# A change to a kernel

A Trainium2 kernel in raw Bass. Each change is traced through the code before it is run; then its result is given, and at the end why.

## The inputs

From the reference program:

~~~python
D_MODEL = 1024
BATCH = 1
SEQ = 256
DEPTH = 2
N_MIXERS = 2
SSM_GROUP = 16
SSM_GROUPS = D_MODEL // SSM_GROUP
SSM_STATE = 64
ATTN_HEADS = 8
ATTN_HD = D_MODEL // ATTN_HEADS // 2
Q_BLOCK = 128
REL_BUCKETS = 32
REL_MAX_EXACT = REL_BUCKETS // 2
REL_MAX_DIST = 128
D_FF = 2816
N_EXPERTS = 8
TOP_K = 2
RMS_EPS = 1e-6
N_SSM_LAYERS = (DEPTH + 1) // 2
N_ATTN_LAYERS = DEPTH // 2
N_DENSE_LAYERS = (DEPTH + 1) // 2
N_MOE_LAYERS = DEPTH // 2
kernel_name = "hybrid_s5_diffattn_moe_trunk"
_drawn_inputs = setup_inputs
def setup_inputs(seed: int = 0) -> dict:
    key = jax.random.key(seed)
    ks = jax.random.split(key, 24)
    nrm = jax.random.normal
    D, G, P, C, F, E = D_MODEL, SSM_GROUPS, SSM_STATE, SSM_GROUP, D_FF, N_EXPERTS
    NA, NB, ND, NM = N_SSM_LAYERS, N_ATTN_LAYERS, N_DENSE_LAYERS, N_MOE_LAYERS
    a_im0 = jnp.pi * jnp.arange(P, dtype=jnp.float32)
    return {
        "x": nrm(ks[0], (BATCH, SEQ, D), jnp.float32),
        "norm_mix_g": 1.0 + 0.01 * nrm(ks[1], (DEPTH, D)),
        "norm_ffn_g": 1.0 + 0.01 * nrm(ks[2], (DEPTH, D)),
        "final_norm_g": 1.0 + 0.01 * nrm(ks[3], (D,)),
        "ssm_a_re": -0.5 + 0.01 * nrm(ks[4], (NA, G, P)),
        "ssm_a_im": a_im0 + 0.01 * nrm(ks[5], (NA, G, P)),
        "ssm_log_dt": jax.random.uniform(ks[6], (NA, G), minval=math.log(1e-3), maxval=math.log(1e-1)),
        "ssm_b_re": nrm(ks[7], (NA, G, P, C)) * (2 * C) ** -0.5,
        "ssm_b_im": nrm(ks[8], (NA, G, P, C)) * (2 * C) ** -0.5,
        "ssm_c_re": nrm(ks[9], (NA, G, C, P)) * (2 * P) ** -0.5,
        "ssm_c_im": nrm(ks[10], (NA, G, C, P)) * (2 * P) ** -0.5,
        "ssm_d": nrm(ks[11], (NA, D)),
        "ssm_w_glu": nrm(ks[12], (NA, D, 2 * D)) * D ** -0.5,
        "attn_w_qkv": nrm(ks[13], (NB, D, 3 * D)) * D ** -0.5,
        "attn_lambda_q1": 0.1 * nrm(ks[14], (NB, ATTN_HD)),
        "attn_lambda_k1": 0.1 * nrm(ks[15], (NB, ATTN_HD)),
        "attn_lambda_q2": 0.1 * nrm(ks[16], (NB, ATTN_HD)),
        "attn_lambda_k2": 0.1 * nrm(ks[17], (NB, ATTN_HD)),
        "attn_subln_g": 1.0 + 0.01 * nrm(ks[18], (NB, 2 * ATTN_HD)),
        "attn_w_o": nrm(ks[19], (NB, D, D)) * D ** -0.5,
        "rel_bias": 0.5 * nrm(ks[20], (REL_BUCKETS, ATTN_HEADS)),
        "ffn_w_gate_up": nrm(ks[21], (ND, D, 2 * F)) * D ** -0.5,
        "ffn_w_down": nrm(ks[22], (ND, F, D)) * F ** -0.5,
        "moe_router": nrm(jax.random.fold_in(ks[23], 0), (NM, D, E)) * D ** -0.5,
        "moe_w_gate_up": nrm(jax.random.fold_in(ks[23], 1), (NM, E, D, 2 * F)) * D ** -0.5,
        "moe_w_down": nrm(jax.random.fold_in(ks[23], 2), (NM, E, F, D)) * F ** -0.5,
    }
def setup_inputs(seed=0):
    import zlib
    import numpy as np
    out = dict(_drawn_inputs(seed))
    spreads = {}
    factors = {'norm_mix_g': 5.277,
     'final_norm_g': 36.128,
     'ssm_a_re': 64.0,
     'attn_lambda_q1': 5.042,
     'attn_subln_g': 27.02,
     'norm_ffn_g': 2.949}
    for name, (base, spread) in spreads.items():
        noise = np.random.default_rng([zlib.crc32(name.encode()), seed]).standard_normal(out[name].shape)
        drawn = base * np.exp(spread * noise) if base else spread * noise
        out[name] = __import__('jax').numpy.asarray(drawn.astype(out[name].dtype))
    for name, factor in factors.items():
        out[name] = (out[name] * factor).astype(out[name].dtype)
    return out
~~~

## The kernel

This version passes the check below. Parts that the changes do not touch are left out, as marked.

~~~python
import math
from contextlib import ExitStack
import concourse.bass as bass
from concourse import mybir
F32 = mybir.dt.float32
F32R = mybir.dt.float32r
I32 = mybir.dt.int32
U32 = mybir.dt.uint32
ALU = mybir.AluOpType
ACT = mybir.ActivationFunctionType
AX = mybir.AxisListType
P = 128
D = 1024
DC = D // P
SEQ = 256
TC = SEQ // P
EPS = 1e-6
BANK = 512
G = 64
C = 16
ST = 64
CH = P // C
NCH = SEQ // CH
# ... lines 24 to 29 stand in the diff
BUCKETS = 32
MAX_EXACT = BUCKETS // 2
MAX_DIST = 128
# ... lines 33 to 43 left out
PART_SLOTS = 6
# ... lines 45 to 49 left out
FIRST_FFN = 2 * GLU_BLOCKS
# ... lines 51 to 72 left out
def trunk(nc, x, norm_mix_g, norm_ffn_g, final_norm_g, ssm_a_re, ssm_a_im, ssm_log_dt, ssm_b_re,
# ... lines 74 to 77 left out
    with ctx:
        def sem(name):
            return ctx.enter_context(nc.semaphore(name))
        def sbuf_in(stack):
            return lambda name, shape, dt=F32: stack.enter_context(nc.sbuf_tensor(name, shape, dt))
        sb = sbuf_in(ctx)
        x_res = sb("x_res", [P, TC, D])
        ident = sb("ident", [P, P])
        ones = sb("ones", [P, P])
        upto = sb("upto", [P, P])
        slot_no = sb("slot_no", [P, P])
        gain_rows = sb("gain_rows", [3 * DC, P])
# ... lines 90 to 96 stand in the diff
        pT = sbuf_in(beside)("pT", [P, 2, 3 * P])
        beside.close()
        final_gain = sbuf_in(beside)("final_gain", [P, D])
        beside.close()
        hT_hi = sb("hT_hi", [P, DC, SEQ], F32R)
        hT_lo = sb("hT_lo", [P, DC, SEQ], F32R)
        raw = [None] * RAW_SLOTS
        EARLY = 2
        for r in range(EARLY):
# ... lines 106 to 139 stand in the diff
            raw[r] = sb(f"raw{r}", [P, TILE])
        hi = [sb(f"hi{k}", [P, PART], F32R) for k in range(PART_SLOTS)]
        lo = [sb(f"lo{k}", [P, PART], F32R) for k in range(PART_SLOTS)]
# ... lines 143 to 180 left out
        def bank(b, n=1):
            return ps[:, b * BANK:(b + n) * BANK]
        SCATTER_BANKS = (4, 5, 1, 3)
        rel_scratch = nc.dram_tensor("rel_scratch", [P, H * RELW], F32, kind="Internal")
        x32_in, xres_in = sem("x32_in"), sem("xres_in")
        prep_in, bc_in, b_in, c_in = sem("prep_in"), sem("bc_in"), sem("b_in"), sem("c_in")
        gain_in, const_in = sem("gain_in"), sem("const_in")
        raw_in = [sem(f"raw_in{r}") for r in range(RAW_SLOTS)]
        hi_ready, lo_wide, lo_down, part_used = (
            sem("hi_ready"), sem("lo_wide"), sem("lo_down"), sem("part_used"))
        pool_const, pool_step = sem("pool_const"), sem("pool_step")
        dve_step, act_step = sem("dve_step"), sem("act_step")
# ... lines 193 to 203 stand in the diff
        ms_ready, rms_ready, o_scaled = sem("ms_ready"), sem("rms_ready"), sem("o_scaled")
        sq_done, xn_ready, hT_ps = sem("sq_done"), sem("xn_ready"), sem("hT_ps")
        hT_gained, hi_sides, lo_sides = sem("hT_gained"), sem("hi_sides"), sem("lo_sides")
        silu_done, act_ready = sem("silu_done"), sem("act_ready")
        actT_ps, actT_hi_ready, actT_lo_ready = sem("actT_ps"), sem("actT_hi_ready"), sem("actT_lo_ready")
        ffn_add = sem("ffn_add")
        qkv_sb = sem("qkv_sb")
        table_in, rel_filled, rel_out, bias_in, lam_ready = (
            sem("table_in"), sem("rel_filled"), sem("rel_out"), sem("bias_in"), sem("lam_ready"))
        sc_ps, sc_sb, max_done, exp_done, probs_ready = (
            sem("sc_ps"), sem("sc_sb"), sem("max_done"), sem("exp_done"), sem("probs_ready"))
        pT_ps, pT_sb, o_ps, osq_done, o_sb = sem("pT_ps"), sem("pT_sb"), sem("o_ps"), sem("osq_done"), sem("o_sb")
        oT_ps, oT_gained, wo_add = sem("oT_ps"), sem("oT_gained"), sem("wo_add")
        router_in, logit_ps, top_diff, top_exp, sel_ready, cnt_ps, routed = (
            sem("router_in"), sem("logit_ps"), sem("top_diff"), sem("top_exp"), sem("sel_ready"),
            sem("cnt_ps"), sem("routed"))
        pick_ready, gate_pick_ready, gather_ps, xe_gained, xeT_hi_ready, xeT_lo_ready = (
            sem("pick_ready"), sem("gate_pick_ready"), sem("gather_ps"), sem("xe_gained"),
            sem("xeT_hi_ready"), sem("xeT_lo_ready"))
        pgT_ps, pgT_sb, ye_sb, scat_ps, scat_add = (
            sem("pgT_ps"), sem("pgT_sb"), sem("ye_sb"), sem("scat_ps"), sem("scat_add"))
        final_ready, out_done = sem("final_ready"), sem("out_done")
        CONSTS = 5
# ... lines 227 to 238 left out
        class Pass:
# ... lines 240 to 242 left out
            def add(self, per_pass, n):
# ... lines 244 to 272 left out
        def split_hi(act_e, at, p):
            r, fills, cols = at.raw(p)
            act_e.wait_ge(raw_in[r], fills * 32)
            if at is not Before or p >= PART_SLOTS:
                act_e.wait_ge(part_used, at.parts(p - PART_SLOTS + 1))
            nc.scalar.activation(hi[at.slot(p)][:, :], raw[r][:, cols], ACT.Copy).then_inc(hi_ready, 1)
# ... lines 279 to 285 left out
        def _(sp):
            sp.dma_start(a_raw[:, 0, :, :], ssm_a_re[0].rearrange("(h i) p -> i h p", h=2)).then_inc(prep_in, 16)
            sp.dma_start(a_raw[:, 1, :, :], ssm_a_im[0].rearrange("(h i) p -> i h p", h=2)).then_inc(prep_in, 16)
# ... lines 289 to 294 stand in the diff
                        "g c p -> (g c) p").rearrange("(k r) p -> r k p", r=P)).then_inc(c_in, 16)
            for r, src in enumerate((ssm_b_re, ssm_b_im)):
# ... lines 297 to 304 stand in the diff
            def tile_dst(r, down_tile, halves):
                if down_tile:
                    return raw[r][:, :].rearrange("p (fc n) -> p fc n", fc=2)
# ... lines 308 to 310 left out
            def load_tile(r, src, down_tile, halves):
                dst = tile_dst(r, down_tile, halves)
                for k in range(2):
                    if down_tile or not halves:
                        part = slice(k * dst.shape[1] // 2, (k + 1) * dst.shape[1] // 2)
                        sp.dma_start(dst[:, part, :], src[:, part, :]).then_inc(raw_in[r], 16)
                    else:
                        sp.dma_start(dst[:, :, k, :], src[:, :, k, :]).then_inc(raw_in[r], 16)
# ... lines 319 to 327 left out
            def load_static(n):
# ... lines 329 to 335 left out
                if n < FIRST_FFN:
                    src = halves_src(glu_w, D, n // 2, n % 2)
                elif n < FIRST_QKV:
                    src, down_tile = mixer_src(gu_w, lambda j: dn_w[j], n - FIRST_FFN)
                else:
                    w, m = (qkv_w, n - FIRST_QKV) if n < FIRST_WO else (wo_w, n - FIRST_WO)
                    src = w[:, 4 * (m % 2):4 * (m % 2) + 4, m // 2 * BANK:(m // 2 + 1) * BANK]
# ... lines 343 to 356 stand in the diff
            sp.dma_start(table[:, :, :], rel_bias.rearrange("b h -> (b h)").unsqueeze(0).to_broadcast(
                [P, BUCKETS * H])).then_inc(table_in, 16)
            for k, src in enumerate((attn_lambda_q1, attn_lambda_k1, attn_lambda_q2, attn_lambda_k2)):
                sp.dma_start(lam_in[:, k, :], src.to_broadcast([P, HD])).then_inc(table_in, 16)
# ... lines 361 to 376 left out
            def load_expert_tile(at, e, t):
# ... lines 378 to 384 left out
                src, down_tile = mixer_src(egu_w[bass.ds(e, 1)].rearrange("o p dc n -> (o p) dc n"),
# ... lines 386 to 408 left out
            sp.dma_start(final_gain[:, :], final_norm_g.unsqueeze(0).to_broadcast([P, D])).then_inc(const_in, 16)
# ... lines 410 to 414 left out
        def _(pool):
            n_step = [0]
            def step(ins):
                n_step[0] += 1
                ins.then_inc(pool_step, 1)
                pool.wait_ge(pool_step, n_step[0])
            step(pool.memset(ident[:, :], 0.0))
            pool.affine_select(out=ident[:, :], in_=ident[:, :], compare_op=ALU.not_equal, fill=1.0,
                               base=0, pattern=[[-1, P]], channel_multiplier=1).then_inc(pool_const, 1)
            step(pool.memset(ones[:, :], 1.0))
            pool.affine_select(out=upto[:, :], in_=ones[:, :], compare_op=ALU.is_ge, fill=0.0,
# ... lines 426 to 464 stand in the diff
            for b in range(BUCKETS):
                lo, hi = SEQ - edges[b + 1], SEQ - edges[b]
                ins = pool.tensor_copy(relrow[:, :, lo:hi], table[:, b, :].unsqueeze(2).to_broadcast([P, H, hi - lo]))
            ins.then_inc(rel_filled, 1)
            for n in range(2 * FIRST_FFN, 2 * FIRST_QKV):
                if Before.is_down(n):
# ... lines 471 to 484 left out
        def _(act_e):
            n_step = [0]
            def step(ins):
                n_step[0] += 1
                ins.then_inc(act_step, 1)
                act_e.wait_ge(act_step, n_step[0])
            def activation(*a, **k):
                return nc.scalar.activation(*a, **k)
            n_root = [0]
            def root(ms):
                n_root[0] += 1
                act_e.wait_ge(ms_ready, n_root[0])
                activation(ms, ms, ACT.Sqrt).then_inc(rms_ready, 1)
            act_e.wait_ge(prep_in, 48)
            activation(dt_[:, :], log_dt[:, :], ACT.Exp).then_inc(act_prep, 1)
            act_e.wait_ge(dve_prep, 1)
            activation(prep[:, 1, :], prep[:, 0, :], ACT.Exp).then_inc(act_prep, 1)
            activation(prep[:, 3, :], prep[:, 2, :], ACT.Sin, scale=0.5).then_inc(act_prep, 1)
            activation(prep[:, 4, :], prep[:, 2, :], ACT.Sin).then_inc(act_prep, 1)
            act_e.wait_ge(x32_in, 16)
            for s in range(CH):
                ins = activation(uT[0:NCH, 0:NCH, :].rearrange("p a b -> p (a b)"), x32[:, s, :], ACT.Square,
                                 accum_out=small[0:NCH, s:s + 1])
# ... lines 508 to 519 stand in the diff
                    activation(bt[:, :, :, :].rearrange("p r i s -> p (r i s)")[:, b * BANK:(b + 1) * BANK],
                               bank(b), ACT.Copy).then_inc(bt_sb, 1)
                act_e.wait_ge(xin_ps, q + 1)
                src = bank(4, 2).rearrange("p (r i v n) -> p r i v n", r=2, i=QP, v=2)
                for h in range(2):
                    part = slice(h * ST, (h + 1) * ST)
# ... lines 526 to 549 stand in the diff
            for n in range(GLU_BLOCKS):
                for p in range(4):
                    if p == 3:
                        act_e.wait_ge(part_used, 4 * n + 4)
                        for c in range(TC):
# ... lines 555 to 558 left out
            def squares(ready, value):
                for c in range(TC):
                    act_e.wait_ge(ready, value(c))
                    activation(xn[:, c, :], x_res[:, c, :], ACT.Square,
                               accum_out=small[:, 8 + c:9 + c]).then_inc(sq_done, 1)
                root(small[:, 8:8 + TC])
            n_hT = [0]
            def round_side(side, ps_banks, ready):
                for k in range(2):
                    act_e.wait_ge(ready[0], ready[1](k))
                    activation(side(k), ps_banks(k), ACT.Copy).then_inc(hi_sides, 1)
# ... lines 570 to 576 left out
            def mixer_pass(at, finish):
                for j in range(J + 1):
# ... lines 579 to 590 left out
                    if j < J:
                        for c in range(at.nb):
                            act_e.wait_ge(actT_ps, at.items(at.nb * j + c + 1))
                            activation(actT_hi[:, c, :], bank(2 + c)[:, 0:2 * P], ACT.Copy).then_inc(actT_hi_ready, 1)
# ... lines 595 to 601 left out
            for n in range(QKV_BLOCKS):
# ... lines 603 to 605 left out
                for m in range(4 if n < 4 else TC):
                    if n < 4:
                        o, src = (qT, kT)[n // 2][:, 4 * (n % 2) + m, :], bank(4 * (n % 2) + m)[:, 0:SEQ]
                    else:
                        o, src = v[:, m, (n - 4) * BANK:(n - 3) * BANK], bank(4 * (n % 2) + m)
# ... lines 611 to 672 left out
            for c in range(TC):
                act_e.wait_ge(scat_add, n_pass * (4 * E))
                activation(xn[:, c, :], x_res[:, c, :], ACT.Square,
                           accum_out=small[:, 8 + c:9 + c]).then_inc(sq_done, 1)
            root(small[:, 8:8 + TC])
        @block.vector
        def _(dve):
            n_step = [0]
            def step(ins):
                n_step[0] += 1
                ins.then_inc(dve_step, 1)
                dve.wait_ge(dve_step, n_step[0])
            tt, ts, stt = dve.tensor_tensor, dve.tensor_scalar, dve.scalar_tensor_tensor
            mul, add, sub = ALU.mult, ALU.add, ALU.subtract
            n_rms = [0]
            def inverse_mean(ms, width):
                step(ts(ms, ms, 1.0 / width, EPS, mul, add))
                dve.reciprocal(ms, ms).then_inc(ms_ready, 1)
                n_rms[0] += 1
                dve.wait_ge(rms_ready, n_rms[0])
            dve.wait_ge(prep_in, 48)
            dve.wait_ge(act_prep, 1)
# ... lines 695 to 711 left out
            tt(w(6), w(6), w(7), add).then_inc(dve_prep, 1)
            dve.wait_ge(dve_prep, 1)
            step(dve.reciprocal(w(6), w(6)))
            dve.wait_ge(act_prep, 4)
# ... lines 716 to 722 left out
            step(tt(w(10), w(10), w(12), add))
            step(tt(w(10), w(10), w(6), mul))
            step(tt(w(11), w(9), arf, mul))
# ... lines 726 to 734 stand in the diff
            for n in (1, 2, 4):
                lo, hi = slice(1, n + 1), slice(n + 1, 2 * n + 1)
                t = tmp_v[:, 0:n * PAIRS].rearrange("p (k i) -> p k i", k=n)
                by = lambda r: pw[:, r, n:n + 1, :].to_broadcast([P, n, PAIRS])
# ... lines 739 to 752 left out
            t = tmp_v[:, 0:PAIRS * C].rearrange("p (i c) -> p i c", i=PAIRS)
            step(tt(bb[:, 0, :, :], b_raw[:, 0, :, :], cf(0), mul))
            step(tt(t, b_raw[:, 1, :, :], cf(1), mul))
            step(tt(bb[:, 0, :, :], bb[:, 0, :, :], t, sub))
            step(tt(bb[:, 1, :, :], b_raw[:, 1, :, :], cf(0), mul))
# ... lines 758 to 789 stand in the diff
                dve.wait_ge(gk_re, q + 1)
            out_powers(0)
            out_powers(1)
            dve.memset(state[:, :, :, 0], 0.0)
            dve.wait_ge(xin_sb, 4 * ROUNDS)
            step(dve.tensor_copy(state[:, :, :, 1], xin[:, :, :, 0]))
            prod = tmp_v[:, 0:4 * PAIRS].rearrange("p (o r i) -> p o r i", o=2, r=2)
            for n in range(1, NCH - 1):
                s_n = state[:, :, :, n].unsqueeze(1).to_broadcast([P, 2, 2, PAIRS])
                step(tt(prod, carry[:, :, :, :], s_n, mul))
                step(tt(prod[:, :, 0, :], prod[:, :, 0, :], prod[:, :, 1, :], add))
                ins = tt(state[:, :, :, n + 1], prod[:, :, 0, :], xin[:, :, :, n], add)
# ... lines 802 to 827 stand in the diff
                split_lo(dve, Before, p)
            dve.wait_ge(xres_in, 16)
            for n in range(GLU_BLOCKS):
                for p in range(4):
                    if p == 3:
                        for c in range(TC):
# ... lines 834 to 836 left out
                            tt(x_res[:, c, n * FH:(n + 1) * FH], x_res[:, c, n * FH:(n + 1) * FH], gate[:, c, :],
                               add).then_inc(glu_add, 1)
# ... lines 839 to 841 left out
            def lo_of_side(o, full, rounded):
                n_side[0] += 1
                dve.wait_ge(hi_sides, n_side[0])
                tt(o, full, rounded.bitcast(F32), sub).then_inc(lo_sides, 1)
            def mixer_pass(at, between):
                for j in range(J + 1):
# ... lines 848 to 859 left out
                    if j < J:
                        for c in range(at.nb):
                            dve.wait_ge(actT_hi_ready, at.items(at.nb * j + c + 1))
                            tt(actT_lo[:, c, :], bank(2 + c)[:, 0:2 * P], actT_hi[:, c, :].bitcast(F32),
                               sub).then_inc(actT_lo_ready, 1)
                        between(j)
            def norm():
                k = n_norm[0]
                dve.wait_ge(sq_done, CH + TC * (k + 1))
                inverse_mean(small[:, 8:8 + TC], D)
                for c in range(TC):
                    ts(xn[:, c, :], x_res[:, c, :], small[:, 8 + c:9 + c], None, mul).then_inc(xn_ready, 1)
# ... lines 872 to 962 left out
            logit, top, first, second, sel, comb = (rt[:, :, k, :] for k in (0, 1, 5, 6, 7, 8))
# ... lines 964 to 993 left out
            def gathered(n):
                for k in range(2):
                    dve.wait_ge(gather_ps, 2 * n + (k - 1))
                    o = bank(6 + k).rearrange("p (dc s) -> p dc s", dc=4)
                    tt(o, o, gain[:, 2, 4 * k:4 * k + 4].unsqueeze(2).to_broadcast([P, 4, P]), mul).then_inc(xe_gained, 1)
                for k in range(2):
                    dve.wait_ge(xeT_hi_ready, 2 * n + (k - 1))
                    tt(xeT_lo[:, 4 * k:4 * k + 4, :], bank(6 + k).rearrange("p (dc s) -> p dc s", dc=4),
                       xeT_hi[:, 4 * k:4 * k + 4, :].bitcast(F32), sub).then_inc(xeT_lo_ready, 1)
            def expert(it):
# ... lines 1004 to 1011 left out
                for u, b in enumerate(SCATTER_BANKS):
# ... lines 1013 to 1015 left out
                    tt(o, o, bank(b), add).then_inc(scat_add, 1)
# ... lines 1017 to 1026 left out
            dve.wait_ge(sq_done, CH + TC * 4)
            inverse_mean(small[:, 8:8 + TC], D)
            for c in range(TC):
                stt(xn[:, c, :], x_res[:, c, :], small[:, 8 + c:9 + c], final_gain[:, :], mul, mul).then_inc(final_ready, 1)
        @block.tensor
        def _(pe):
            mm = pe.matmul
            def transpose(o, i, n=P):
                return pe.transpose(o, i, ident[0:n, 0:n])
            pe.wait_ge(pool_const, CONSTS)
            pe.wait_ge(c_in, 64)
            for r in range(2):
                for k in range(4):
                    ins = transpose(bank(4 + r)[:, k * P:(k + 1) * P], c_raw[:, r, k, :, :].rearrange("p h s -> p (h s)"))
# ... lines 1041 to 1048 stand in the diff
            for g in range(G):
                b, k = divmod(g, C)
                ins = transpose(bank(b)[:, k * NCH:(k + 1) * NCH], h32[:, g, :, :].rearrange("n s c -> n (s c)"), NCH)
                if k == C - 1:
                    ins.then_inc(u_ps, 1)
            for q in range(ROUNDS):
                pe.wait_ge(bp_re, q + 1)
                pe.wait_ge(bp_im, q + 1)
                for b in range(4):
                    if q == 0:
                        pe.wait_ge(u_sb, b + 1)
                    else:
# ... lines 1061 to 1067 stand in the diff
                    pe.wait_ge(act_prep, 6)
                else:
                    pe.wait_ge(xin_sb, 4 * q)
                for r in range(2):
                    for i in range(QP):
                        g = q * QP + i
                        at = (r * QP + i) * 2 * NCH
# ... lines 1075 to 1131 stand in the diff
                else:
                    pe.wait_ge(lo_wide, at.wide(p + 1))
                return hi[at.slot(p)], lo[at.slot(p)]
            def split_mm(o, left, right, first, last):
                mm(o, left[0], right[0], start=first, stop=False)
# ... lines 1137 to 1153 left out
            pe.wait_ge(lo_sides, 2 * ROUNDS)
# ... lines 1155 to 1214 left out
            def score_products(h):
# ... lines 1216 to 1219 left out
                for m in range(2):
                    part = slice(m * HD, (m + 1) * HD)
# ... lines 1222 to 1321 left out
~~~

## The check

Each version is built for the chip and then run in the instruction-level simulator with its race detector on. The run must end, and the outputs must be finite and agree with the reference within bounds. A version can fail by a data race, a semaphore race, a deadlock, NaN or inf, wrong values, a read of memory that it has not written, or a refusal by the build. The simulator fills memory that was never written with NaN and refuses most reads of bytes that still belong to an earlier tile.

## Change 1, to the kernel above

~~~diff
--- before.py
+++ after.py
@@ -24,6 +24,7 @@
 PAIRS = G // 2
 QP = 8
 ROUNDS = PAIRS // QP
+POOL_PAIRS = 5
 KP = CH + 1
 H = 8
 HD = 64
@@ -90,7 +91,7 @@
         gain = sb("gain", [P, 3, DC])
         small = sb("small", [P, 64])
         beside = ExitStack()
-        bc32 = sbuf_in(beside)("bc32", [NCH, 2, D])
+        bp = sbuf_in(beside)("bp", [P, 2, 2, QP, CH, C])
         beside.close()
         sc = sbuf_in(beside)("sc", [P, 2, 2, 3 * P])
         probs = sbuf_in(beside)("probs", [P, 2, 3 * P])
@@ -106,34 +107,44 @@
             raw[r] = sb(f"raw{r}", [P, TILE])
         ssm_stack = ExitStack()
         ss = sbuf_in(ssm_stack)
-        h32 = ss("h32", [NCH, G, CH, C])
         a_raw = ss("a_raw", [PAIRS, 2, 2, ST])
         log_dt = ss("log_dt", [PAIRS, 2])
         dt_ = ss("dt_", [PAIRS, 2])
+        gain_raw = ss("gain_raw", [G, CH, C])
+        gain_u = ss("gain_u", [P, G])
+        skip_raw = ss("skip_raw", [PAIRS, 2, C])
+        skip = ss("skip", [2 * C, PAIRS, C])
+        eye2 = ss("eye2", [2 * C, C])
         prep = ss("prep", [PAIRS, 14, P])
         coef4 = ss("coef4", [P, 4, PAIRS])
         b_raw = ss("b_raw", [P, 2, PAIRS, C])
-        c_raw = ss("c_raw", [P, 2, 4, 2, ST])
+        c_stack = ExitStack()
+        c_raw = sbuf_in(c_stack)("c_raw", [P, 2, 4, 2, ST])
+        c_stack.close()
+        c_neg = ss("c_neg", [P, 2, PAIRS, C])
         c_q = ss("c_q", [P, 2, PAIRS, C])
         bb = ss("bb", [P, 2, PAIRS, C])
+        bb_diag = ss("bb_diag", [P, 2, PAIRS, 2, C])
         pw = ss("pw", [P, 2, KP, PAIRS])
         pr = ss("pr", [P, 2, CH, PAIRS])
         carry = ss("carry", [P, 2, 2, PAIRS])
         tmp_v = ss("tmp_v", [P, QP * KP * C])
         tmp_p = ss("tmp_p", [P, QP * KP * C])
         uT = ss("uT", [P, G, NCH])
+        bt_stack = ExitStack()
+        bt = sbuf_in(bt_stack)("bt", [P, 2, QP, P])
+        bt_stack.close()
+        y64 = ss("y64", [2 * NCH, 2, CH, P])
+        toep = ss("toep", [P, 2, 2, QP, P])
+        state_diag = ss("state_diag", [P, 2, PAIRS, 2, NCH])
+        x_stack = ExitStack()
+        x32 = sbuf_in(x_stack)("x32", [NCH, CH, D])
+        h32 = sbuf_in(x_stack)("h32", [NCH, G, CH, C])
+        x_stack.close()
+        gk = ss("gk", [P, ROUNDS, 2, QP, KP, C])
         xin = ss("xin", [P, 2, PAIRS, NCH])
         state = ss("state", [P, 2, PAIRS, NCH])
-        kern = ss("kern", [C, 2 * QP, P])
-        toep = ss("toep", [P, 2, 2 * QP, P])
-        x_stack = ExitStack()
-        x32 = sbuf_in(x_stack)("x32", [NCH, CH, D])
-        x_stack.close()
-        bp = ss("bp", [P, 2, QP, CH, C])
-        bt = ss("bt", [P, 2, QP, P])
-        gk = ss("gk", [P, 2, 2, QP, KP, C])
-        y32 = bp[0:NCH, :, :, :, :].rearrange("n r i s c -> n (r i s c)").rearrange(
-            "n (t h d) -> n t h d", t=CH, h=2)
+        kern = ss("kern", [2 * C, 2, QP, P])
         ssm_stack.close()
         xn = sb("xn", [P, TC, D])
         for r in range(EARLY, RAW_SLOTS):
@@ -193,11 +204,12 @@
         pe_prep, act_prep = sem("pe_prep"), sem("act_prep")
         dve_prep, coef_ready = sem("dve_prep"), sem("coef_ready")
         u_ps, u_sb = sem("u_ps"), sem("u_sb")
-        h_ready, hd_ready = sem("h_ready"), sem("hd_ready")
+        h_ready, zeroed = sem("h_ready"), sem("zeroed")
         bp_re, bp_im, bt_ps, bt_sb = sem("bp_re"), sem("bp_im"), sem("bt_ps"), sem("bt_sb")
         xin_ps, xin_sb = sem("xin_ps"), sem("xin_sb")
         gk_re, gk_im, kern_ps, kern_sb = sem("gk_re"), sem("gk_im"), sem("kern_ps"), sem("kern_sb")
-        toep_in, toep_zero = sem("toep_in"), sem("toep_zero")
+        toep_in, inside_done = sem("toep_in"), sem("inside_done")
+        bb_diag_ready, state_top, state_bottom = sem("bb_diag_ready"), sem("state_top"), sem("state_bottom")
         state_ready, y_ps, y_sb = sem("state_ready"), sem("y_ps"), sem("y_sb")
         yT_ps, gelu_done = sem("yT_ps"), sem("gelu_done")
         glu_sig, glu_add = sem("glu_sig"), sem("glu_add")
@@ -289,6 +301,9 @@
             sp.dma_start(log_dt[:, :], ssm_log_dt[0].rearrange("(h i) -> i h", h=2),
                          allow_slow_non_contiguous=True).then_inc(prep_in, 16)
             sp.dma_start(x32[:, :, :], x[0].rearrange("(n t) d -> n t d", t=CH)).then_inc(x32_in, 16)
+            sp.dma_start(gain_raw[:, :, :], norm_mix_g[0:1, :].rearrange("o (g c) -> g o c", c=C).to_broadcast(
+                [G, CH, C])).then_inc(bc_in, 16)
+            sp.dma_start(skip_raw[:, :, :], ssm_d[0].rearrange("(h i c) -> i h c", h=2, c=C)).then_inc(bc_in, 16)
             for r, src in enumerate((ssm_c_re, ssm_c_im)):
                 for h in range(2):
                     sp.dma_start(c_raw[:, r, :, h, :], src[0][h * PAIRS:(h + 1) * PAIRS].rearrange(
@@ -297,8 +312,6 @@
                 for h in range(2):
                     sp.dma_start(b_raw[h * ST:(h + 1) * ST, r, :, :],
                                  src[0][h * PAIRS:(h + 1) * PAIRS].rearrange("i p c -> p i c")).then_inc(b_in, 16)
-            for k, src in enumerate((norm_mix_g[0:1, :], ssm_d[0:1, :])):
-                sp.dma_start(bc32[:, k, :], src.to_broadcast([NCH, D])).then_inc(bc_in, 16)
             for k, src in enumerate((norm_ffn_g[0], norm_mix_g[1], norm_ffn_g[1])):
                 sp.dma_start(gain_rows[k * DC:(k + 1) * DC, :], src.rearrange("(c p) -> c p", p=P)).then_inc(gain_in, 16)
             sp.dma_start(x_res[:, :, :], x[0].rearrange("(c p) d -> p c d", p=P)).then_inc(xres_in, 16)
@@ -343,14 +356,15 @@
                 load_tile(n % RAW_SLOTS, src, down_tile, halves)
             for n in range(EARLY):
                 load_static(n)
+            sp.wait_ge(zeroed, 1)
             for q in range(ROUNDS):
-                sp.wait_ge(toep_zero, 1)
-                sp.wait_ge(kern_sb, 4 * (q + 1))
+                sp.wait_ge(kern_sb, 2 * (q + 1))
                 if q >= 2:
-                    sp.wait_ge(y_ps, 4 * (q - 1))
+                    sp.wait_ge(inside_done, q - 1)
                 for s in range(CH):
-                    sp.dma_start(toep[s * C:(s + 1) * C, q % 2, :, s * C:P],
-                                 kern[:, :, 0:P - s * C]).then_inc(toep_in, 16)
+                    for h in range(2):
+                        sp.dma_start(toep[s * C:(s + 1) * C, q % 2, h, :, s * C:P],
+                                     kern[h * C:(h + 1) * C, q % 2, :, 0:P - s * C]).then_inc(toep_in, 16)
             sp.wait_ge(yT_ps, 4)
             for n in range(EARLY, FIRST_FFN):
                 load_static(n)
@@ -426,39 +440,33 @@
                                base=0, pattern=[[1, P]], channel_multiplier=-1).then_inc(pool_const, 1)
             pool.iota(slot_no[:, :], [[1, P]], base=0, channel_multiplier=0,
                       allow_small_or_imprecise_dtypes=True).then_inc(pool_const, 3)
-            pool.memset(toep[:, :, :, :], 0.0).then_inc(toep_zero, 1)
-            t = tmp_p[:, 0:QP * CH * C].rearrange("p (i s c) -> p i s c", i=QP, s=CH)
+            pool.memset(bb_diag[:, :, :, :, :], 0.0)
+            pool.memset(state_diag[:, :, :, :, :], 0.0)
+            pool.memset(toep[:, :, :, :, :], 0.0).then_inc(zeroed, 1)
             pool.wait_ge(dve_prep, 2)
-            pool.wait_ge(h_ready, 1)
-            for q in range(ROUNDS):
-                if q >= 1:
-                    pool.wait_ge(bt_ps, 4 * q)
-                i = slice(q * QP, (q + 1) * QP)
-                b_of = lambda r: bb[:, r, i, :].unsqueeze(2).to_broadcast([P, QP, CH, C])
-                p_of = lambda r: pr[:, r, :, i].rearrange("p s i -> p i s").unsqueeze(3).to_broadcast([P, QP, CH, C])
-                step(pool.tensor_tensor(bp[:, 1, :, :, :], b_of(0), p_of(1), ALU.mult))
-                step(pool.tensor_tensor(t, b_of(1), p_of(0), ALU.mult))
-                pool.tensor_tensor(bp[:, 1, :, :, :], bp[:, 1, :, :, :], t, ALU.add).then_inc(bp_im, 1)
-            def skip():
-                pool.wait_ge(u_sb, 4)
-                for s in range(CH):
-                    ins = pool.tensor_tensor(h32[:, :, s, :], h32[:, :, s, :],
-                                             bc32[:, 1, :].rearrange("n (g c) -> n g c", g=G), ALU.mult)
-                ins.then_inc(hd_ready, 1)
-            t9 = tmp_p[:, :].rearrange("p (i k c) -> p i k c", i=QP, k=KP)
+            t = tmp_p[:, 0:POOL_PAIRS * CH * C].rearrange("p (i s c) -> p i s c", i=POOL_PAIRS, s=CH)
             for q in range(ROUNDS):
                 if q >= 2:
-                    pool.wait_ge(y_ps, 4 * (q - 1))
+                    pool.wait_ge(bt_ps, 4 * (q - 1))
+                i = slice(q * QP, q * QP + POOL_PAIRS)
+                b_of = lambda r: bb[:, r, i, :].unsqueeze(2).to_broadcast([P, POOL_PAIRS, CH, C])
+                p_of = lambda r: pr[:, r, :, i].rearrange("p s i -> p i s").unsqueeze(3).to_broadcast(
+                    [P, POOL_PAIRS, CH, C])
+                o = bp[:, q % 2, 1, 0:POOL_PAIRS, :, :]
+                step(pool.tensor_tensor(o, b_of(0), p_of(1), ALU.mult))
+                step(pool.tensor_tensor(t, b_of(1), p_of(0), ALU.mult))
+                pool.tensor_tensor(o, o, t, ALU.add).then_inc(bp_im, 1)
+            t9 = tmp_p[:, :].rearrange("p (i k c) -> p i k c", i=QP, k=KP)
+            pool.wait_ge(act_prep, 6)
+            pool.wait_ge(u_ps, 4)
+            for q in range(ROUNDS):
                 i = slice(q * QP, (q + 1) * QP)
-                c_of = lambda r: c_q[:, r, i, :].unsqueeze(2).to_broadcast([P, QP, KP, C])
+                c_of = lambda r: c_neg[:, r, i, :].unsqueeze(2).to_broadcast([P, QP, KP, C])
                 p_of = lambda r: pw[:, r, :, i].rearrange("p k i -> p i k").unsqueeze(3).to_broadcast([P, QP, KP, C])
-                g = gk[:, q % 2, 1, :, :, :]
+                g = gk[:, q, 1, :, :, :]
                 step(pool.tensor_tensor(g, c_of(0), p_of(1), ALU.mult))
                 step(pool.tensor_tensor(t9, c_of(1), p_of(0), ALU.mult))
-                step(pool.tensor_tensor(g, g, t9, ALU.add))
-                pool.tensor_scalar(g, g, -1.0, None, ALU.mult).then_inc(gk_im, 1)
-                if q == 1:
-                    skip()
+                pool.tensor_tensor(g, g, t9, ALU.add).then_inc(gk_im, 1)
             pool.wait_ge(table_in, 16 * 6)
             edges = bucket_edges()
             step(pool.memset(relrow[:, :, :], NEG))
@@ -508,12 +516,22 @@
                 ins.then_inc(sq_done, 1)
                 act_e.wait_ge(sq_done, s + 1)
             root(small[0:NCH, 0:CH])
+            act_e.wait_ge(rms_ready, 1)
+            for s in range(CH):
+                ins = activation(h32[:, :, s, :], x32[:, s, :].rearrange("n (g c) -> n g c", g=G), ACT.Copy,
+                                 scale=small[0:NCH, s:s + 1])
+            ins.then_inc(h_ready, 1)
             act_e.wait_ge(pe_prep, 1)
             for r in range(2):
-                activation(c_q[:, r, :, :].rearrange("p i c -> p (i c)"), bank(4 + r), ACT.Copy).then_inc(act_prep, 1)
-            for b in range(4):
-                act_e.wait_ge(u_ps, b + 1)
-                activation(uT[:, b * C:(b + 1) * C, :].rearrange("p g n -> p (g n)"), bank(b), ACT.Copy).then_inc(u_sb, 1)
+                o = lambda z: z[:, r, :, :].rearrange("p i c -> p (i c)")
+                activation(o(c_neg), bank(4 + r), ACT.Copy, scale=-1.0)
+                activation(o(c_q), bank(4 + r), ACT.Copy).then_inc(act_prep, 1)
+            act_e.wait_ge(dve_prep, 2)
+            act_e.wait_ge(zeroed, 1)
+            for h in range(2):
+                part = slice(h * ST, (h + 1) * ST)
+                activation(bb_diag[part, :, :, h, :].rearrange("p r i c -> p (r i) c"),
+                           bb[part, :, :, :].rearrange("p r i c -> p (r i) c"), ACT.Copy).then_inc(bb_diag_ready, 1)
             for q in range(ROUNDS):
                 for b in range(4):
                     act_e.wait_ge(bt_ps, 4 * q + b + 1)
@@ -526,24 +544,31 @@
                     for r in range(2):
                         activation(xin[part, r, q * QP:(q + 1) * QP, :], src[part, r, :, h, :],
                                    ACT.Copy).then_inc(xin_sb, 1)
+            def responses(q):
+                if q >= 2:
+                    act_e.wait_ge(toep_in, 16 * 2 * CH * (q - 1))
+                for b in range(2):
+                    act_e.wait_ge(kern_ps, 2 * q + b + 1)
+                    activation(kern[:, q % 2, 4 * b:4 * b + 4, :].rearrange("p i k -> p (i k)"),
+                               bank(4 + b)[0:2 * C, :], ACT.Copy).then_inc(kern_sb, 1)
+            responses(0)
+            responses(1)
+            act_e.wait_ge(state_ready, 1)
             for q in range(ROUNDS):
-                if q >= 1:
-                    act_e.wait_ge(toep_in, 16 * CH * q)
-                for b in range(4):
-                    act_e.wait_ge(kern_ps, 4 * q + b + 1)
-                    activation(kern[:, 4 * b:4 * b + 4, :].rearrange("p g k -> p (g k)"), bank(4 + b % 2)[0:C, :],
-                               ACT.Copy).then_inc(kern_sb, 1)
+                activation(state_diag[0:ST, :, q * QP:(q + 1) * QP, 0, :], state[0:ST, :, q * QP:(q + 1) * QP, :],
+                           ACT.Copy).then_inc(state_top, 1)
             for p in range(2):
                 split_hi(act_e, Before, p)
             for b in range(4):
+                if b + 2 < ROUNDS:
+                    responses(b + 2)
                 act_e.wait_ge(yT_ps, b + 1)
-                act_e.wait_ge(hd_ready, 1)
                 out_t = bank(6 + b % 2)
                 activation(out_t, out_t, ACT.Gelu_apprx_tanh).then_inc(gelu_done, 1)
                 act_e.wait_ge(gelu_done, b + 1)
                 for k in range(2):
                     activation(hT_hi[:, b + 4 * k, :].rearrange("p (n t) -> p t n", t=CH),
-                               out_t[:, k * SEQ:(k + 1) * SEQ].rearrange("p (t n) -> p t n", t=CH),
+                               out_t.rearrange("p (t h n) -> p h t n", t=CH, h=2)[:, k],
                                ACT.Copy).then_inc(hi_sides, 1)
             for p in range(2, PART_SLOTS):
                 split_hi(act_e, Before, p)
@@ -726,9 +751,16 @@
             step(tt(w(12), w(7), aif, mul))
             step(tt(w(11), w(11), w(12), sub))
             tt(w(11), w(11), w(6), mul).then_inc(coef_ready, 1)
+            dve.wait_ge(sq_done, CH)
+            inverse_mean(small[0:NCH, 0:CH], D)
             dve.wait_ge(pe_prep, 3)
             step(dve.tensor_copy(gain[:, :, :].rearrange("p k c -> p (k c)"), bank(7)[:, 0:3 * DC]))
             step(dve.tensor_copy(coef4[:, :, :].rearrange("p k i -> p (k i)"), bank(6)[:, 0:4 * PAIRS]))
+            dve.tensor_copy(gain_u[:, :], bank(6)[:, P:P + G])
+            dve.wait_ge(pool_const, CONSTS)
+            step(tt(eye2[:, :], ident[0:2 * C, 0:C], ident[0:2 * C, C:2 * C], add))
+            tt(skip[:, :, :], eye2[:, :].unsqueeze(1).to_broadcast([2 * C, PAIRS, C]),
+               bank(6)[0:2 * C, P + G:P + G + PAIRS].unsqueeze(2).to_broadcast([2 * C, PAIRS, C]), mul)
             dve.memset(pw[:, 0, 0, :], 1.0)
             dve.memset(pw[:, 1, 0, :], 0.0)
             step(dve.tensor_copy(pw[:, :, 1, :], coef4[:, 0:2, :]))
@@ -758,32 +790,37 @@
             step(tt(t, b_raw[:, 0, :, :], cf(1), mul))
             tt(bb[:, 1, :, :], bb[:, 1, :, :], t, add).then_inc(dve_prep, 1)
             dve.wait_ge(dve_prep, 2)
-            dve.wait_ge(sq_done, CH)
-            dve.wait_ge(bc_in, 32)
-            inverse_mean(small[0:NCH, 0:CH], D)
-            for s in range(CH):
-                ins = stt(h32[:, :, s, :], x32[:, s, :].rearrange("n (g c) -> n g c", g=G), small[0:NCH, s:s + 1],
-                          bc32[:, 0, :].rearrange("n (g c) -> n g c", g=G), mul, mul)
-            ins.then_inc(h_ready, 1)
-            dve.wait_ge(h_ready, 1)
-            t = tmp_v[:, 0:QP * CH * C].rearrange("p (i s c) -> p i s c", i=QP, s=CH)
-            for q in range(ROUNDS):
-                if q >= 1:
-                    dve.wait_ge(bt_ps, 4 * q)
-                i = slice(q * QP, (q + 1) * QP)
-                b_of = lambda r: bb[:, r, i, :].unsqueeze(2).to_broadcast([P, QP, CH, C])
-                p_of = lambda r: pr[:, r, :, i].rearrange("p s i -> p i s").unsqueeze(3).to_broadcast([P, QP, CH, C])
-                step(tt(bp[:, 0, :, :, :], b_of(0), p_of(0), mul))
-                step(tt(t, b_of(1), p_of(1), mul))
-                tt(bp[:, 0, :, :, :], bp[:, 0, :, :, :], t, sub).then_inc(bp_re, 1)
+            def in_powers(q):
+                if q >= 2:
+                    dve.wait_ge(bt_ps, 4 * (q - 1))
+                for r, first, op in ((1, POOL_PAIRS, add), (0, 0, sub)):
+                    n = QP - first
+                    t = tmp_v[:, 0:n * CH * C].rearrange("p (i s c) -> p i s c", i=n, s=CH)
+                    i = slice(q * QP + first, (q + 1) * QP)
+                    b_of = lambda z: bb[:, z, i, :].unsqueeze(2).to_broadcast([P, n, CH, C])
+                    p_of = lambda z: pr[:, z, :, i].rearrange("p s i -> p i s").unsqueeze(3).to_broadcast([P, n, CH, C])
+                    o = bp[:, q % 2, r, first:QP, :, :]
+                    step(tt(o, b_of(0), p_of(r), mul))
+                    step(tt(t, b_of(1), p_of(1 - r), mul))
+                    ins = tt(o, o, t, op)
+                    if r == 1:
+                        step(ins)
+                ins.then_inc(bp_re, 1)
                 dve.wait_ge(bp_re, q + 1)
+            in_powers(0)
+            for b in range(4):
+                dve.wait_ge(u_ps, b + 1)
+                tt(uT[:, b * C:(b + 1) * C, :], bank(b).rearrange("p (g n) -> p g n", g=C),
+                   gain_u[:, b * C:(b + 1) * C].unsqueeze(2).to_broadcast([P, C, NCH]), mul).then_inc(u_sb, 1)
+            for q in range(1, ROUNDS):
+                in_powers(q)
             dve.wait_ge(act_prep, 6)
             def out_powers(q):
                 t9 = tmp_v[:, :].rearrange("p (i k c) -> p i k c", i=QP, k=KP)
                 i = slice(q * QP, (q + 1) * QP)
                 c_of = lambda r: c_q[:, r, i, :].unsqueeze(2).to_broadcast([P, QP, KP, C])
                 p_of = lambda r: pw[:, r, :, i].rearrange("p k i -> p i k").unsqueeze(3).to_broadcast([P, QP, KP, C])
-                g = gk[:, q % 2, 0, :, :, :]
+                g = gk[:, q, 0, :, :, :]
                 step(tt(g, c_of(0), p_of(0), mul))
                 step(tt(t9, c_of(1), p_of(1), mul))
                 tt(g, g, t9, sub).then_inc(gk_re, 1)
@@ -802,26 +839,29 @@
                 if n < NCH - 2:
                     step(ins)
             ins.then_inc(state_ready, 1)
+            dve.wait_ge(state_ready, 1)
+            dve.wait_ge(zeroed, 1)
             def lo_of_output(q):
                 dve.wait_ge(hi_sides, 2 * (q + 1))
                 for k in range(2):
                     o = lambda z: z[:, q + 4 * k, :].rearrange("p (n t) -> p t n", t=CH)
-                    tt(o(hT_lo), bank(6 + q % 2)[:, k * SEQ:(k + 1) * SEQ].rearrange("p (t n) -> p t n", t=CH),
+                    tt(o(hT_lo), bank(6 + q % 2).rearrange("p (t h n) -> p h t n", t=CH, h=2)[:, k],
                        o(hT_hi).bitcast(F32), sub).then_inc(lo_sides, 1)
-            dve.wait_ge(hd_ready, 1)
             for q in range(ROUNDS):
-                for b in range(4):
-                    half, k = divmod(b, 2)
-                    g = half * PAIRS + q * QP + 4 * k
-                    dve.wait_ge(y_ps, 4 * q + b + 1)
-                    if q >= 1:
-                        dve.wait_ge(yT_ps, q)
-                    tt(y32[:, :, half, 4 * k * C:4 * (k + 1) * C].rearrange("n t (g c) -> n g t c", g=4),
-                       h32[:, g:g + 4, :, :], bank(b)[0:NCH, :].rearrange("n (g t c) -> n g t c", g=4, t=CH),
-                       add).then_inc(y_sb, 1)
-                if q + 2 < ROUNDS:
-                    out_powers(q + 2)
-                if q >= 1:
+                dve.tensor_copy(state_diag[ST:P, :, q * QP:(q + 1) * QP, 1, :],
+                                state[ST:P, :, q * QP:(q + 1) * QP, :]).then_inc(state_bottom, 1)
+            out_powers(2)
+            for q in range(ROUNDS):
+                if q >= 2:
+                    dve.wait_ge(yT_ps, q - 1)
+                for b in range(2):
+                    dve.wait_ge(y_ps, 2 * q + b + 1)
+                    dve.tensor_copy(y64[:, q % 2, :, 4 * b * C:4 * (b + 1) * C].rearrange("n t (i c) -> n i t c", i=4),
+                                    bank(2 * (q % 2) + b)[0:2 * NCH, :].rearrange("n (i t c) -> n i t c", i=4, t=CH)
+                                    ).then_inc(y_sb, 1)
+                if q == 0:
+                    out_powers(3)
+                else:
                     lo_of_output(q - 1)
             lo_of_output(ROUNDS - 1)
             for p in range(PART_SLOTS):
@@ -1041,8 +1081,11 @@
             ins.then_inc(pe_prep, 1)
             pe.wait_ge(coef_ready, 1)
             for k in range(4):
-                ins = transpose(bank(6)[:, k * PAIRS:(k + 1) * PAIRS], prep[:, 8 + k, :], PAIRS)
-            ins.then_inc(pe_prep, 1)
+                transpose(bank(6)[:, k * PAIRS:(k + 1) * PAIRS], prep[:, 8 + k, :], PAIRS)
+            pe.wait_ge(bc_in, 32)
+            transpose(bank(6)[:, P:P + G], gain_raw[:, :, :].rearrange("g s c -> g (s c)"), G)
+            transpose(bank(6)[0:2 * C, P + G:P + G + PAIRS], skip_raw[:, :, :].rearrange("i h c -> i (h c)"),
+                      PAIRS).then_inc(pe_prep, 1)
             pe.wait_ge(gain_in, 48)
             transpose(bank(7)[:, 0:3 * DC], gain_rows[:, :], 3 * DC).then_inc(pe_prep, 1)
             pe.wait_ge(h_ready, 1)
@@ -1061,7 +1104,7 @@
                         pe.wait_ge(bt_sb, 4 * (q - 1) + b + 1)
                     for k in range(4):
                         r, i = divmod(4 * b + k, QP)
-                        ins = transpose(bank(b)[:, k * P:(k + 1) * P], bp[:, r, i, :, :].rearrange("p s c -> p (s c)"))
+                        ins = transpose(bank(b)[:, k * P:(k + 1) * P], bp[:, q % 2, r, i, :, :].rearrange("p s c -> p (s c)"))
                     ins.then_inc(bt_ps, 1)
                 pe.wait_ge(bt_sb, 4 * (q + 1))
                 if q == 0:
@@ -1075,57 +1118,65 @@
                         ins = mm(bank(4, 2)[:, at:at + 2 * NCH], bt[:, r, i, :], uT[:, g::PAIRS, :],
                                  start=True, stop=True)
                 ins.then_inc(xin_ps, 1)
-            def groups(q):
-                for b in range(4):
-                    half, k = divmod(b, 2)
-                    yield b, [(half, 4 * k + n) for n in range(4)]
             def impulse(q):
                 pe.wait_ge(gk_re, q + 1)
                 pe.wait_ge(gk_im, q + 1)
                 if q == 0:
+                    pe.wait_ge(bb_diag_ready, 2)
                     pe.wait_ge(xin_sb, 4 * ROUNDS)
-                for b, members in groups(q):
-                    if 4 * q + b >= 2:
-                        pe.wait_ge(kern_sb, 4 * q + b - 1)
-                    for n, (half, i) in enumerate(members):
-                        part = slice(half * ST, (half + 1) * ST)
+                for b in range(2):
+                    if q >= 1:
+                        pe.wait_ge(kern_sb, 2 * (q - 1) + b + 1)
+                    o = bank(4 + b)[0:2 * C, :]
+                    for n in range(4):
+                        i = 4 * b + n
                         for r in range(2):
-                            ins = mm(bank(4 + b % 2)[0:C, n * P:(n + 1) * P], bb[part, r, q * QP + i, :],
-                                     gk[part, q % 2, r, i, 0:CH, :], start=(r == 0), stop=(r == 1))
-                    ins.then_inc(kern_ps, 1)
-            def mixer_out(q):
-                pe.wait_ge(toep_in, 16 * CH * (q + 1))
-                for b, members in groups(q):
-                    if q >= 1:
-                        pe.wait_ge(y_sb, 4 * (q - 1) + b + 1)
-                    for n, (half, i) in enumerate(members):
-                        part = slice(half * ST, (half + 1) * ST)
-                        o = bank(b)[0:NCH, n * P:(n + 1) * P]
-                        mm(o, uT[:, half * PAIRS + q * QP + i, :], toep[:, q % 2, 4 * b + n, :],
-                           start=True, stop=False)
+                            mm(o[:, n * P:(n + 1) * P], bb_diag[:, r, q * QP + i, :, :].rearrange("p h c -> p (h c)"),
+                               gk[:, q, r, i, 0:CH, :], start=(n == 0 and r == 0), stop=False)
+                    at = q * QP + 4 * b
+                    mm(o.rearrange("m (n k) -> m n k", n=4)[:, :, 0:C], ident[0:2 * C, 0:2 * C],
+                       skip[:, at:at + 4, :], start=False, stop=True).then_inc(kern_ps, 1)
+            def inside(q):
+                pe.wait_ge(toep_in, 16 * 2 * CH * (q + 1))
+                if q >= 2:
+                    pe.wait_ge(y_sb, 2 * (q - 1))
+                for b in range(2):
+                    for n in range(4):
+                        for h in range(2):
+                            i = 4 * b + n
+                            ins = mm(bank(2 * (q % 2) + b)[h * NCH:(h + 1) * NCH, n * P:(n + 1) * P],
+                                     uT[:, h * PAIRS + q * QP + i, :], toep[:, q % 2, h, i, :],
+                                     start=(n == 0), stop=False)
+                ins.then_inc(inside_done, 1)
+            def carried(q):
+                pe.wait_ge(state_top, q + 1)
+                pe.wait_ge(state_bottom, q + 1)
+                for b in range(2):
+                    for n in range(4):
+                        i = 4 * b + n
                         for r in range(2):
-                            ins = mm(o, state[part, r, q * QP + i, :], gk[part, q % 2, r, i, 1:KP, :],
-                                     start=False, stop=(r == 1))
+                            ins = mm(bank(2 * (q % 2) + b)[0:2 * NCH, n * P:(n + 1) * P],
+                                     state_diag[:, r, q * QP + i, :, :].rearrange("p h n -> p (h n)"),
+                                     gk[:, q, r, i, 1:KP, :], start=False, stop=(r == 1))
                     ins.then_inc(y_ps, 1)
             def mixer_out_T(q):
-                pe.wait_ge(y_sb, 4 * (q + 1))
+                pe.wait_ge(y_sb, 2 * (q + 1))
                 if q >= 2:
                     pe.wait_ge(lo_sides, 2 * (q - 1))
-                for half in range(2):
-                    for s in range(CH):
-                        ins = transpose(bank(6 + q % 2)[:, half * SEQ + s * NCH:half * SEQ + (s + 1) * NCH],
-                                        y32[:, s, half, :], NCH)
+                for s in range(CH):
+                    ins = transpose(bank(6 + q % 2)[:, s * 2 * NCH:(s + 1) * 2 * NCH], y64[:, q % 2, s, :], 2 * NCH)
                 ins.then_inc(yT_ps, 1)
             impulse(0)
             impulse(1)
-            pe.wait_ge(state_ready, 1)
-            mixer_out(0)
-            for q in range(1, ROUNDS):
-                if q + 1 < ROUNDS:
-                    impulse(q + 1)
-                mixer_out_T(q - 1)
-                mixer_out(q)
-            mixer_out_T(ROUNDS - 1)
+            inside(0)
+            inside(1)
+            for q in range(ROUNDS):
+                carried(q)
+                if q + 2 < ROUNDS:
+                    impulse(q + 2)
+                mixer_out_T(q)
+                if q + 2 < ROUNDS:
+                    inside(q + 2)
             def part_ready(at, p):
                 if at.is_down(p):
                     pe.wait_ge(lo_down, at.down(p + 1))
~~~

### Trace

1. The diff in order.
- `POOL_PAIRS = 5` is new.
- `bp` replaces `bc32` in `beside`.
- SSM buffers are reordered. New ones are `gain_raw`, `gain_u`, `skip_raw`, `skip`, `eye2`, `c_neg` (over `c_raw`), `bb_diag`, `y64` (over `bt`) and `state_diag`. `gk`, `xin`, `state` and `kern` lie over `x32`/`h32`, and `gk` holds 4 rounds.
- Semaphores: `hd_ready` and `toep_zero` go; `zeroed`, `inside_done`, `bb_diag_ready`, `state_top` and `state_bottom` come.
- SP loads the gain and skip rows; toep copies become 16 per round.
- Pool zeroes three buffers and builds part of `bp` im and all of `gk` im.
- ACT writes `h32`, `c_neg`, `bb_diag`, `kern` (two slots) and half of `state_diag`.
- DVE scales `uT`, builds `skip`, and writes `bp`, `gk` re and `y64`.
- PE runs `impulse`, `inside`, `carried` and `mixer_out_T` on banks 0-7.

2. Space, in bytes per partition.
- Before the SSM stack: x_res 8192, four 512-byte tiles 2048, gain_rows 512, gain 96, small 256, hT_hi and hT_lo 16384. The two early raw tiles hold 4 x 512 floats each by the qkv source shape, 16384. Sum 43872.
- SSM: about 4096 through `eye2`, prep 7168, coef4 512, b_raw 4096, c_neg 4096, c_q 4096, bb 4096, bb_diag 8192, pw 2304, pr 2048, carry 512, tmp_v and tmp_p 9216, uT 8192, bt 8192, toep 16384, state_diag 16384, x32+h32 65536. Sum about 165120.
- Total 208992, against about 208 KiB. It fits by about 4000 bytes.

3. Overlays. `gk` (36864) reaches past `x32` into `h32`. Do Pool and DVE write it too soon? Pool waits `act_prep` 6, which ACT issues after its `x32` reads, and `u_ps` 4, after the `h32` transposes. DVE has both waits as well. `c_neg` is written after `pe_prep` 1, which the last `c_raw` transpose raises. `bp` is 16384 bytes, exactly hT_hi plus hT_lo, and those are written only after `yT_ps`, behind all `bt_ps` transposes on PE. These close.

4. Start-up order. ACT `root` needs `ms_ready`; DVE reaches `inverse_mean` after `coef_ready`, with no wait on PE in between. ACT then writes `h32` and raises `h_ready` before `pe_prep` 1, and PE's `h_ready` wait follows its three preps. No cycle. The `bc_in` target of 32 covers exactly two copies.

5. PSUM groups. NCH = 32, so `inside` with h = 0, 1 writes partitions 0-31 and 32-63, separate quadrants. Each has `start` at n == 0; later columns find bits clear and overwrite, as the Trainium skill's PSUM page says of a zero region being bank x quadrants. `carried` then adds over 0-63 without a start. `impulse` starts once per bank, and the skip product with `ident[0:32, 0:32]` adds to columns 0-15 of each pair. `skip[(h c), i, c']` is eye2 times d, which is right, and `uT` carries gain and rms. The sign in `c_neg` gives -(re·im + im·re), as before.

6. Semaphore `toep_in`. Each round adds 8 x 2 x 16 = 256. SP for round q:
`sp.wait_ge(kern_sb, 2 * (q + 1))`, `if q >= 2: sp.wait_ge(inside_done, q - 1)`, then 16 DMAs.
- q = 0: waits `kern_sb` 2, issues 16 copies.
- q = 1: waits `kern_sb` 4 only, issues 16 more.
Does anything hold round 1 until round 0 has landed? `kern_sb` 3 and 4 come from `responses(1)`. There `if q >= 2` skips the `toep_in` wait, and the slot is `kern[:, 1]`. Its `kern_ps` 3, 4 come from `impulse(1)`, which waits `gk_re`, `gk_im` 2 and `kern_sb` 1, 2. None depends on a toep copy landing. The removed ACT code waited `toep_in >= 16 * CH * q` before refilling `kern`, which had kept the rounds apart.

7. Consumers of that count. PE `inside(0)`: `pe.wait_ge(toep_in, 16 * 2 * CH * (q + 1))` = 256. Both rounds can be in flight, up to 512. Could 256 consist of increments from both? The Trainium skill's DMA page says each engine posts its own +1 as its share lands, that completion is not FIFO per issuing engine, and that two DMAs in flight on one semaphore can satisfy the first one's wait early. So round 1's increments can meet the wait for round 0, with some of `toep[:, 0]` not landed. `responses(2)` has the same flaw: it waits 256 and then overwrites `kern[:, 0]`, which round 0 copies may still read. A middle trip, q = 2: SP needs `inside_done` 1 and `kern_sb` 6, with round 1 possibly still open, so `inside(1)`'s 512 needs separate care. `inside(1)` follows `inside(0)` on PE, and round 2 may be issued while it waits. Last trip, `inside(3)`: 1024 is the full total, exact. The finding stands for round 0's count.

8. Early weight parts. ACT runs `split_hi(act_e, Before, p)` for p = 0, 1 after `state_top`, now before `responses(2)`. `hi[0]`, `hi[1]` follow `xn` and raw tiles 2 onward, so they start at (RAW_SLOTS - 1) x 8192 from the SSM base, if allocation is stack-like. RAW_SLOTS is in a left-out line. For 6 that is 40960-49152: `carry`, `tmp_v` and `tmp_p`, which `out_powers(2)` and Pool's `gk` rounds may be using. For 8 it is 57344-65536: the tail of `uT` and `y64`. Formerly all `kern_ps` had arrived before these splits. A data race is therefore likely here too, though it rests on the unseen constant, and it comes after the long state recurrence.

9. Remaining places. `y64` is double-buffered: DVE waits `yT_ps` q - 1 for q >= 2. `inside(2)` waits `y_sb` 2 before rewriting banks 0, 1. `mixer_out_T(2)` waits `lo_sides` 2 for bank 6. `toep` zeroing is ordered by `zeroed` before SP's copies. `bb_diag` and `state_diag` halves are written after `zeroed`. These hold.

10. Forecast. The `toep_in` count is ambiguous from the printed lines alone, on every schedule in which rounds 0 and 1 are unordered, and PE meets it at `inside(0)`. That comes before ACT's early splits, which wait for `state_ready`. A semaphore race is expected first, with the overlap of `hi` as the second candidate.

Verdict before the run: it fails with a semaphore race (chance of passing: 6 in 100).

### Result

The version failed with a semaphore race.

~~~text
SemaphoreRace: PE (I-5509) waits for semaphore $145 toep_in >= 256, which can be met by SP (I-76) (incremented it to 16), SP (I-77) (incremented it to 32), SP (I-78) (incremented it to 48), SP (I-79) (incremented it to 64), SP (I-80) (incremented it to 80), SP (I-81) (incremented it to 96), SP (I-82) (incremented it to 112), SP (I-83) (incremented it to 128), SP (I-84) (incremented it to 144), SP (I-85) (incremented it to 160), SP (I-86) (incremented it to 176), SP (I-87) (incremented it to 192), SP (I-88) (incremented it to 208), SP (I-89) (incremented it to 224), SP (I-90) (incremented it to 240), SP (I-91) (incremented it to 256) and also by SP (I-79) (incremented it to 64), SP (I-80) (incremented it to 80), SP (I-81) (incremented it to 96), SP (I-82) (incremented it to 112), SP (I-83) (incremented it to 128), SP (I-84) (incremented it to 144), SP (I-85) (incremented it to 160), SP (I
~~~

## Why change 1 failed

Another version passed the same check. Against the failing version (the hunks that bear on the fault; 3 others are left out):

~~~diff
--- before.py
+++ after.py
@@ -208,7 +209,8 @@
         bp_re, bp_im, bt_ps, bt_sb = sem("bp_re"), sem("bp_im"), sem("bt_ps"), sem("bt_sb")
         xin_ps, xin_sb = sem("xin_ps"), sem("xin_sb")
         gk_re, gk_im, kern_ps, kern_sb = sem("gk_re"), sem("gk_im"), sem("kern_ps"), sem("kern_sb")
-        toep_in, inside_done = sem("toep_in"), sem("inside_done")
+        toep_in = [sem(f"toep_in{k}") for k in range(2)]
+        inside_done = sem("inside_done")
         bb_diag_ready, state_top, state_bottom = sem("bb_diag_ready"), sem("state_top"), sem("state_bottom")
         state_ready, y_ps, y_sb = sem("state_ready"), sem("y_ps"), sem("y_sb")
         yT_ps, gelu_done = sem("yT_ps"), sem("gelu_done")
@@ -364,7 +366,7 @@
                 for s in range(CH):
                     for h in range(2):
                         sp.dma_start(toep[s * C:(s + 1) * C, q % 2, h, :, s * C:P],
-                                     kern[h * C:(h + 1) * C, q % 2, :, 0:P - s * C]).then_inc(toep_in, 16)
+                                     kern[h * C:(h + 1) * C, q % 2, :, 0:P - s * C]).then_inc(toep_in[q % 2], 16)
             sp.wait_ge(yT_ps, 4)
             for n in range(EARLY, FIRST_FFN):
                 load_static(n)
@@ -546,7 +549,7 @@
                                    ACT.Copy).then_inc(xin_sb, 1)
             def responses(q):
                 if q >= 2:
-                    act_e.wait_ge(toep_in, 16 * 2 * CH * (q - 1))
+                    act_e.wait_ge(toep_in[q % 2], 16 * 2 * CH * (q // 2))
                 for b in range(2):
                     act_e.wait_ge(kern_ps, 2 * q + b + 1)
                     activation(kern[:, q % 2, 4 * b:4 * b + 4, :].rearrange("p i k -> p (i k)"),
@@ -557,8 +560,6 @@
             for q in range(ROUNDS):
                 activation(state_diag[0:ST, :, q * QP:(q + 1) * QP, 0, :], state[0:ST, :, q * QP:(q + 1) * QP, :],
                            ACT.Copy).then_inc(state_top, 1)
-            for p in range(2):
-                split_hi(act_e, Before, p)
             for b in range(4):
                 if b + 2 < ROUNDS:
                     responses(b + 2)
@@ -570,7 +571,7 @@
                     activation(hT_hi[:, b + 4 * k, :].rearrange("p (n t) -> p t n", t=CH),
                                out_t.rearrange("p (t h n) -> p h t n", t=CH, h=2)[:, k],
                                ACT.Copy).then_inc(hi_sides, 1)
-            for p in range(2, PART_SLOTS):
+            for p in range(PART_SLOTS):
                 split_hi(act_e, Before, p)
             for n in range(GLU_BLOCKS):
                 for p in range(4):
@@ -1137,16 +1138,17 @@
                     mm(o.rearrange("m (n k) -> m n k", n=4)[:, :, 0:C], ident[0:2 * C, 0:2 * C],
                        skip[:, at:at + 4, :], start=False, stop=True).then_inc(kern_ps, 1)
             def inside(q):
-                pe.wait_ge(toep_in, 16 * 2 * CH * (q + 1))
+                pe.wait_ge(toep_in[q % 2], 16 * 2 * CH * (q // 2 + 1))
                 if q >= 2:
                     pe.wait_ge(y_sb, 2 * (q - 1))
                 for b in range(2):
+                    mm(bank(2 * (q % 2) + b)[0:2 * NCH, :], zero[:, 0:2 * NCH], zero[:, :], start=True, stop=False)
                     for n in range(4):
                         for h in range(2):
                             i = 4 * b + n
                             ins = mm(bank(2 * (q % 2) + b)[h * NCH:(h + 1) * NCH, n * P:(n + 1) * P],
                                      uT[:, h * PAIRS + q * QP + i, :], toep[:, q % 2, h, i, :],
-                                     start=(n == 0), stop=False)
+                                     start=False, stop=False)
                 ins.then_inc(inside_done, 1)
             def carried(q):
                 pe.wait_ge(state_top, q + 1)
~~~

`inside(0)` waits `toep_in` for `16 * 2 * CH * (q + 1)` = 256. This is exactly the 16 copies of round 0 at 16 each, which the message gives as I-76 to I-91. Nothing keeps round 1's 16 copies back until then. SP's q = 1 needs only `kern_sb` 4. That comes from `responses(1)`, where `if q >= 2` skips the `toep_in` wait because `kern` now has two slots.

Up to 512 can therefore be in flight on one semaphore, and a mixture can reach 256. The message's second set starts at I-79. Its end is cut off, but round 1 increments likely stand in for I-76 to I-78.

The old kernel had one `kern`. Its `act_e.wait_ge(toep_in, 16 * CH * q)` held back the next round's `kern_sb` until the previous copies had landed.

The message shows the rule, and the Trainium skill's DMA page agrees: a wait for only some of the DMAs in flight on one semaphore can be met by the others. The 16 copies of one round may share a semaphore, because the wait is for their full total. `toep_in[q % 2]` in SP, `responses` and `inside`, with targets counted by `q // 2`, is a cure. Round 2 shares round 0's semaphore but needs `inside_done` 1. A chip would be exposed too: by that page, PE could read parts of `toep[:, 0]` before they land (not run).

The trace in hindsight. The forecast was right, by the true cause; step 6 decided it.

Step 7 is partly false. "with round 1 possibly still open" and "round 2 may be issued while it waits": SP's q = 2 needs `kern_sb` 6, hence `impulse(2)`, which PE issues after `inside(1)`, so round 1 has landed by then and 512 is exact there. "then overwrites `kern[:, 0]`, which round 0 copies may still read": `responses(2)` waits `kern_ps` 5 before writing, also from `impulse(2)`, after both rounds landed. Only its semaphore wait is ambiguous.

Step 8 rests on the left-out `RAW_SLOTS` and a guessed part size. The result leaves it open. The passing version removes the early `split_hi` loop, so that risk is gone there. Step 5's accumulation reading is also unsettled: the passing version first zeroes all 64 partitions with a matmul.

To carry over. When a staging buffer gains a second slot and its first refill waits are skipped, recheck every wait on the shared DMA semaphore: the dropped wait may have been what kept two rounds out of flight together.
